# Strassen left factors for the down projection: sums formed in the FFN phase and kept in DRAM, factor splits shared with the plain tail, and a new prefetch pace

A Trainium2 kernel in Tile, reviewed for correctness before it was run.

## The reference

~~~python
import math
import jax, jax.numpy as jnp
from jax import lax
import numpy as np
D_MODEL = 2048
BATCH = 1
SEQ = 512
DEPTH = 1
HEAD_DIM = 128
N_HEADS_SB = 8
N_HEADS_DSA = 8
N_IDX_HEADS = 16
IDX_DIM = 64
TOPK_MAX = 256
D_FF = 5632
CONV_WIDTH = 3
N_BUCKETS = 32
MAX_DISTANCE = 128
Q_BLOCK = 128
EPS = 1e-6
W_SB = N_HEADS_SB * HEAD_DIM
W_DSA = N_HEADS_DSA * HEAD_DIM
IN_SIZES = (W_SB, W_SB, W_SB, W_DSA, W_DSA, W_DSA,
            N_IDX_HEADS * IDX_DIM, IDX_DIM, N_IDX_HEADS, D_MODEL, D_MODEL)
P_IN = 3 * W_SB + 3 * W_DSA + N_IDX_HEADS * IDX_DIM + IDX_DIM + N_IDX_HEADS + 2 * D_MODEL
kernel_name = 'hybrid_stickbreak_dsa_convffn_block'
def rms_norm(x, g):
    xf = x.astype(jnp.float32)
    y = xf * lax.rsqrt(jnp.mean(xf * xf, axis=-1, keepdims=True) + EPS)
    return (y * g.astype(jnp.float32)).astype(x.dtype)
def modulate(h, shift, scale):
    return h * (1.0 + scale[:, None, :]) + shift[:, None, :]
def split_columns(z):
    cuts, acc = [], 0
    for s in IN_SIZES[:-1]:
        acc += s
        cuts.append(acc)
    return jnp.split(z, cuts, axis=-1)
def rel_bucket(dist):
    n = jnp.maximum(dist, 0)
    max_exact = N_BUCKETS // 2
    nf = jnp.maximum(n, 1).astype(jnp.float32)
    large = max_exact + (jnp.log(nf / max_exact) / math.log(MAX_DISTANCE / max_exact)
                         * (N_BUCKETS - max_exact)).astype(jnp.int32)
    large = jnp.minimum(large, N_BUCKETS - 1)
    return jnp.where(n < max_exact, n, large)
def stick_breaking_attention(q, k, v):
    B, S, H, Dh = q.shape
    n_blk = S // Q_BLOCK
    kf = k.astype(jnp.float32)
    vf = v.astype(jnp.float32)
    key_pos = jnp.arange(S)
    scale = HEAD_DIM ** -0.5
    def block(i):
        start = i * Q_BLOCK
        qb = lax.dynamic_slice_in_dim(q, start, Q_BLOCK, axis=1).astype(jnp.float32)
        z = jnp.einsum('bqhd,bshd->bhqs', qb, kf) * scale
        q_pos = start + jnp.arange(Q_BLOCK)
        causal = key_pos[None, :] < q_pos[:, None]
        log_beta = jax.nn.log_sigmoid(z)
        log_keep = jnp.where(causal, jax.nn.log_sigmoid(-z), 0.0)
        suffix = lax.cumsum(log_keep, axis=3, reverse=True) - log_keep
        a = jnp.where(causal, jnp.exp(log_beta + suffix), 0.0)
        return jnp.einsum('bhqs,bshd->bqhd', a, vf)
    out = lax.map(block, jnp.arange(n_blk))
    return out.transpose(1, 0, 2, 3, 4).reshape(B, S, H * Dh).astype(q.dtype)
def indexer_sparse_attention(q, k, v, q_idx, k_idx, w_idx, rel_bias):
    B, S, H, Dh = q.shape
    n_blk = S // Q_BLOCK
    n_sel = min(TOPK_MAX, S // 4)
    kf = k.astype(jnp.float32)
    vf = v.astype(jnp.float32)
    kif = k_idx.astype(jnp.float32)
    key_pos = jnp.arange(S)
    scale = HEAD_DIM ** -0.5
    idx_scale = IDX_DIM ** -0.5
    gather = jax.vmap(lambda arr, ix: arr[ix])
    def block(i):
        start = i * Q_BLOCK
        q_pos = start + jnp.arange(Q_BLOCK)
        qi = lax.dynamic_slice_in_dim(q_idx, start, Q_BLOCK, axis=1).astype(jnp.float32)
        wi = lax.dynamic_slice_in_dim(w_idx, start, Q_BLOCK, axis=1).astype(jnp.float32)
        per_head = jax.nn.relu(jnp.einsum('bqhd,bsd->bqhs', qi, kif) * idx_scale)
        score = jnp.einsum('bqh,bqhs->bqs', wi, per_head)
        causal = key_pos[None, :] <= q_pos[:, None]
        score = jnp.where(causal[None], score, -jnp.inf)
        _, sel = lax.top_k(score, n_sel)
        valid = sel <= q_pos[None, :, None]
        k_sel = gather(kf, sel)
        v_sel = gather(vf, sel)
        qb = lax.dynamic_slice_in_dim(q, start, Q_BLOCK, axis=1).astype(jnp.float32)
        logits = jnp.einsum('bqhd,bqkhd->bhqk', qb, k_sel) * scale
        bias = rel_bias.astype(jnp.float32)[rel_bucket(q_pos[None, :, None] - sel)]
        logits = logits + bias.transpose(0, 3, 1, 2)
        logits = jnp.where(valid[:, None], logits, -jnp.inf)
        p = jax.nn.softmax(logits, axis=-1)
        return jnp.einsum('bhqk,bqkhd->bqhd', p, v_sel)
    out = lax.map(block, jnp.arange(n_blk))
    return out.transpose(1, 0, 2, 3, 4).reshape(B, S, H * Dh).astype(q.dtype)
def causal_dwconv(a, w, b):
    S = a.shape[1]
    ap = jnp.pad(a, ((0, 0), (CONV_WIDTH - 1, 0), (0, 0)))
    y = b
    for j in range(CONV_WIDTH):
        y = y + ap[:, j:j + S, :] * w[j]
    return y
def setup_inputs(seed: int = 0) -> dict:
    key = jax.random.key(seed)
    ks = jax.random.split(key, 20)
    f32 = jnp.float32
    def nrm(k, shape, fan_in):
        return jax.random.normal(k, shape, f32) * fan_in ** -0.5
    return {
        'x': jax.random.normal(ks[0], (BATCH, SEQ, D_MODEL), f32),
        'c': jax.random.normal(ks[1], (BATCH, D_MODEL), f32),
        'w_ada': 0.5 * nrm(ks[2], (DEPTH, D_MODEL, 6 * D_MODEL), D_MODEL),
        'b_ada': 0.01 * jax.random.normal(ks[3], (DEPTH, 6 * D_MODEL), f32),
        'g_mix': 1.0 + 0.05 * jax.random.normal(ks[4], (DEPTH, D_MODEL), f32),
        'w_in': nrm(ks[5], (DEPTH, D_MODEL, P_IN), D_MODEL),
        'w_o_sb': nrm(ks[6], (DEPTH, W_SB, D_MODEL), W_SB),
        'w_o_dsa': nrm(ks[7], (DEPTH, W_DSA, D_MODEL), W_DSA),
        'w_out': nrm(ks[8], (DEPTH, D_MODEL, D_MODEL), D_MODEL),
        'rel_bias': 0.5 * jax.random.normal(ks[9], (N_BUCKETS, N_HEADS_DSA), f32),
        'g_ffn': 1.0 + 0.05 * jax.random.normal(ks[10], (DEPTH, D_MODEL), f32),
        'w_gate': nrm(ks[11], (DEPTH, D_MODEL, D_FF), D_MODEL),
        'w_up': nrm(ks[12], (DEPTH, D_MODEL, D_FF), D_MODEL),
        'conv_w': nrm(ks[13], (DEPTH, CONV_WIDTH, D_FF), CONV_WIDTH),
        'conv_b': 0.01 * jax.random.normal(ks[14], (DEPTH, D_FF), f32),
        'w_down': nrm(ks[15], (DEPTH, D_FF, D_MODEL), D_FF),
        'g_final': 1.0 + 0.05 * jax.random.normal(ks[16], (D_MODEL,), f32),
    }
def reference(x, c, w_ada, b_ada, g_mix, w_in, w_o_sb, w_o_dsa, w_out, rel_bias,
              g_ffn, w_gate, w_up, conv_w, conv_b, w_down, g_final):
    B, S, _ = x.shape
    c_act = jax.nn.silu(c)
    for l in range(DEPTH):
        mod = c_act @ w_ada[l] + b_ada[l]
        sh1, sc1, gt1, sh2, sc2, gt2 = jnp.split(mod, 6, axis=-1)
        h = modulate(rms_norm(x, g_mix[l]), sh1, sc1)
        z = h @ w_in[l]
        (q_sb, k_sb, v_sb, q_ds, k_ds, v_ds, q_ix, k_ix, w_ix,
         gate_sb, gate_ds) = split_columns(z)
        hs = (B, S, N_HEADS_SB, HEAD_DIM)
        hd = (B, S, N_HEADS_DSA, HEAD_DIM)
        o_sb = stick_breaking_attention(q_sb.reshape(hs), k_sb.reshape(hs), v_sb.reshape(hs))
        o_ds = indexer_sparse_attention(
            q_ds.reshape(hd), k_ds.reshape(hd), v_ds.reshape(hd),
            q_ix.reshape(B, S, N_IDX_HEADS, IDX_DIM), k_ix,
            w_ix * (N_IDX_HEADS ** -0.5), rel_bias)
        merged = (jax.nn.sigmoid(gate_sb) * (o_sb @ w_o_sb[l])
                  + jax.nn.sigmoid(gate_ds) * (o_ds @ w_o_dsa[l]))
        x = x + gt1[:, None, :] * (merged @ w_out[l])
        h = modulate(rms_norm(x, g_ffn[l]), sh2, sc2)
        a = causal_dwconv(h @ w_gate[l], conv_w[l], conv_b[l])
        y = (jax.nn.silu(a) * (h @ w_up[l])) @ w_down[l]
        x = x + gt2[:, None, :] * y
    return rms_norm(x, g_final)
_drawn_inputs = setup_inputs
def setup_inputs(seed=0):
    import zlib
    import numpy as np
    out = dict(_drawn_inputs(seed))
    spreads = {}
    factors = {'b_ada': 5.336, 'g_mix': 5.743, 'rel_bias': 4.001, 'g_ffn': 3.661, 'conv_b': 25.533}
    for name, (base, spread) in spreads.items():
        noise = np.random.default_rng([zlib.crc32(name.encode()), seed]).standard_normal(out[name].shape)
        drawn = base * np.exp(spread * noise) if base else spread * noise
        out[name] = __import__('jax').numpy.asarray(drawn.astype(out[name].dtype))
    for name, factor in factors.items():
        out[name] = (out[name] * factor).astype(out[name].dtype)
    return out
~~~

## The kernel before

This version passed the check below.

Parts that the change does not touch are left out, as marked.

~~~python
import math
from contextlib import ExitStack
import numpy as np
import concourse.bass as bass
import concourse.tile as tile
from concourse import mybir
from concourse._compat import with_exitstack
from concourse.masks import make_identity
F32 = mybir.dt.float32
F32R = mybir.dt.float32r
AF = mybir.ActivationFunctionType
OP = mybir.AluOpType
S = 512
D = 2048
KT = D // 128
TT = S // 128
HD = 128
NH = 8
NIX = 16
DIX = 64
NSEL = 128
DFF = 5632
FT = DFF // 128
NB = 32
EPS = 1e-6
C_QSB, C_KSB, C_VSB = 0, 1024, 2048
C_QDS, C_KDS, C_VDS = 3072, 4096, 5120
C_QIX, C_KIX, C_GSB, C_GDS = 6144, 7168, 7248, 9296
SH1, SC1, GT1, SH2, SC2, GT2 = range(6)
FILL = -3.3e38
CAUSAL = -3.0e38
NEG = -1.0e30
TAB = 640
NSLOT = 63
AHEAD = 20
LEAD = 10
AHEAD = 10
SP0 = 22
GR = (1,2,2,2,2,2,2,2,1)
PLAIN = 4
DELAY = 3
IXY = 8
R0 = 1
R1 = 8
RT = 4
PD = 6
TKS = 0
TKN = 2
C0 = 2
RM = 1
ROOM = 3
ROOM2 = 5
DSF = 8
OP1 = 0
PW = 0
MPE = 'vvv'
MPF = 'vvv'
MPN = 3
DSK = 4
OSE = 'pppp'
MSE = 'vvvv'
PM = 'pppppv'
R1N = 4
HF = 1
SUP = 'vppp'
SUP1 = 'pppp'
SCE = 'vp'
S1E = 'pp'
HA = 2
CH = (8,8,6)
PA = 2
PB = 2
YE = 'vvvvn'
FR = 1
NS2 = 3
LC = 8
LC1 = 5
ADP = 'vvvvvvvvvvvvvvvv'
RF0 = 4
CAPS = (0,0,0,0,1,1,1,2,2,3,4,4,5,6,7,8)
PK = 10
SC0 = 4
LS = 8
L0 = 1
BY_DMA = 14
def bucket_table():
    d = 511 - np.arange(TAB)
    n = np.maximum(d, 0)
    half = NB // 2
    nf = np.maximum(n, 1).astype(np.float32)
    big = half + (np.log(nf / np.float32(half)) / np.float32(math.log(128 / half)) * np.float32(NB - half)).astype(np.int32)
    b = np.where(n < half, n, np.minimum(big, NB - 1))
    return (np.arange(NB)[:, None] == b[None, :]).astype(np.float32)
@with_exitstack
def block_kernel(ctx, tc, x, c, w_ada, b_ada, g_mix, w_in, w_o_sb, w_o_dsa, w_out, rel_bias,
                 g_ffn, w_gate, w_up, conv_w, conv_b, w_down, g_final, buckets, out, dbg=None):
    nc = tc.nc
    x, w_ada, w_in, w_o_sb, w_o_dsa, w_out = x[0], w_ada[0], w_in[0], w_o_sb[0], w_o_dsa[0], w_out[0]
    w_gate, w_up, conv_w, w_down, out = w_gate[0], w_up[0], conv_w[0], w_down[0], out[0]
    def pool(name, bufs, space=None):
        kw = {} if space is None else {"space": space}
        return ctx.enter_context(tc.tile_pool(name=name, bufs=bufs, **kw))
# ... lines 103 to 107 left out
    psum = pool("psum", 8, bass.MemoryType.PSUM)
    dram = pool("dram", 1, bass.MemoryType.DRAM)
    ctx.enter_context(tc.manual_schedule())
    def T(dt=F32):
        return slots.tile([128, 512], dt, tag="slot", name="slot")
    def ps():
        return psum.tile([128, 512], F32, tag="ps", name="ps")
    def dump(name, ap):
        if dbg is not None:
            dbg(name, ap)
    steps = []
# ... lines 119 to 132 left out
    def advance(q, n=1):
        while q and n > 0:
            try:
                next(q[0])
                n -= 1
            except StopIteration:
# ... lines 139 to 151 left out
    def is_seven(spec):
        return isinstance(spec[5], str) and spec[5][0:5] == "seven"
    def load(spec):
        w, k0, nk, c0, nn, kind = spec
        raw = wraw.tile([128, 1792], F32, tag="raw", name="raw")
        if is_seven(spec):
            b, wb = seven_blocks(raw, spec)
            for u in (2, 3) if kind == "seven by dma" else (0,):
                nc.sync.dma_start(b[:, :, u], wb[:, :, 1, 1])
            nc.sync.dma_start(b[:, :, 4:6], wb[:, :, 0])
            nc.sync.dma_start(b[:, :, 6], wb[:, :, 1, 0])
            return raw
        r = raw[:, 0:nk * nn]
        cols = c0 if isinstance(c0, tuple) else (c0,)
        m = nn // len(cols)
        for i, c in enumerate(cols):
            nc.sync.dma_start(r.rearrange("p (k n) -> p k n", n=nn)[:, :, m * i:m * (i + 1)],
                              w[128 * k0:128 * (k0 + nk), c:c + m].rearrange("(k p) n -> p k n", p=128))
        return r
    def loaded_sums(r, spec):
        if spec[5] == "seven by dma":
            b, wb = seven_blocks(r, spec)
            for u in range(2):
                nc.gpsimd.dma_start(b[:, :, 2 + u], wb[:, :, u, 1 - u], accum_op=OP.add)
    def sums_of(r, spec):
        if not is_seven(spec):
            return
        b, _ = seven_blocks(r, spec)
# ... lines 180 to 183 left out
    def convert(r, spec):
        nn, kind = spec[4], spec[5]
        h = wsp.tile([128, 1792], F32R, tag="wh", name="wh")
        l = wsp.tile([128, 1792], F32R, tag="wl", name="wl")
        if is_seven(spec):
            nc.scalar.copy(h, r)
            nc.vector.tensor_sub(l, r, h.bitcast(F32))
            return tuple(v.rearrange("p (q b c) -> p q b c", q=spec[2] // 2, b=7) for v in (h, l))
        h, l = h[:, 0:r.shape[1]], l[:, 0:r.shape[1]]
        nc.scalar.copy(h, r)
        if kind == "low later":
            lows.append(lambda: nc.vector.tensor_sub(l, r, h.bitcast(F32)))
# ... lines 196 to 198 left out
    def ahead():
        def loads(n):
            while len(raws) < min(n, len(units)):
                raws.append(load(units[len(raws)]))
        def sums(n):
            while len(summed_) < min(n, len(units)):
                k = len(summed_)
                sums_of(raws[k], units[k])
                summed_.append(k)
        while len(parts) < min(at[0] + 3, len(units)):
            n = len(parts)
            loads(n + 4)
            while len(added_) < min(n + 3, len(units)):
                loaded_sums(raws[len(added_)], units[len(added_)])
                added_.append(True)
            sums(n + 2)
            parts.append(convert(raws[n], units[n]))
            raws[n] = None
# ... lines 217 to 232 left out
    cv = const.tile([128, KT], F32, name="cv")
# ... lines 234 to 240 left out
    GROUPS = [(sum(GR[:i]), sum(GR[:i + 1])) for i in range(len(GR))]
# ... lines 242 to 245 left out
    def first_load(n):
        while len(first_raw) < min(n, len(first_cols)):
            k0, k1, k, nk = first_cols[len(first_raw)]
            raw = T().rearrange("p (k v n) -> p k v n", k=nk, v=2)
            for i in range(nk):
                nc.sync.dma_start(raw[:, i], wav2[:, k + i, SH1:SC1 + 1, 128 * k0:128 * k1])
            first_raw.append(raw)
    first_load(8)
    ident = const.tile([128, 128], F32, name="ident")
    make_identity(nc, ident)
    ones = const.tile([128, 128], F32, name="ones")
# ... lines 257 to 264 left out
    ones_r = const.tile([128, 128], F32R, name="ones_r")
    nc.vector.tensor_copy(ones_r, cst[:, 0:128])
    tri_r = const.tile([128, 128], F32R, name="tri_r")
    nc.vector.tensor_copy(tri_r, cst[:, 128:256])
    past_r = const.tile([128, 128], F32R, name="past_r")
    nc.vector.tensor_copy(past_r, cst[:, 256:384])
    ident_r = const.tile([128, 128], F32R, name="ident_r")
    nc.vector.tensor_copy(ident_r, ident)
    mask = const.tile([128, 1280], F32, name="mask")
# ... lines 274 to 277 left out
    c_act = const.tile([128, KT], F32, name="c_act")
    nc.scalar.activation(c_act, cv, AF.Silu)
    vecs = const.tile([128, 128], F32, name="vecs")
    pv = ps()
    nc.tensor.transpose(pv[:, 0:128], rows, ident)
    nc.vector.tensor_copy(vecs, pv[:, 0:128])
    def mm3(o, sh, sl, mh, ml, start, stop, skip=False):
        nc.tensor.matmul(o, lhsT=sh, rhs=mh, start=start, stop=False, skip_group_check=skip)
        nc.tensor.matmul(o, lhsT=sh, rhs=ml, start=False, stop=False, skip_group_check=skip)
        nc.tensor.matmul(o, lhsT=sl, rhs=mh, start=False, stop=stop, skip_group_check=skip)
    def proj_t(w, c0, nt, acts, done, k0=0, k1=KT, width=128, early=False, before=None):
        st = {}
        def go(h, l, kk, nk):
            if kk == k0:
                st["b"] = [ps() for _ in range(nt)]
            for k in range(kk, kk + nk):
                ah, al = acts[k]
                for n in range(nt):
                    c = slice(n * width, (n + 1) * width)
                    mm3(st["b"][n][0:width, :], h[:, k - kk, c], l[:, k - kk, c], ah, al, k == k0, k == k1 - 1)
            if kk + nk == k1:
                done(st["b"])
        for kk in range(k0, k1, 4):
            nk = min(4, k1 - kk)
            if before is not None:
                F(lambda kk=kk: before(kk))
            U(w, kk, nk, c0, nt * width, lambda h, l, kk=kk, nk=nk: go(h, l, kk, nk), early)
    def proj_n(w, c0, acts, done):
        st = {}
        def go(h, l, kk):
            if kk == 0:
                st["b"] = [ps() for _ in range(2)]
            for k in range(kk, kk + 4):
                ah, al = acts[k]
                for t in range(TT):
                    s = slice(128 * t, 128 * (t + 1))
                    o = st["b"][t // 2][:, 256 * (t % 2):256 * (t % 2) + 256]
                    mm3(o, ah[:, s], al[:, s], h[:, k - kk, :], l[:, k - kk, :], k == 0 and t % 2 == 0, k == KT - 1 and t % 2 == 1, True)
            if kk + 4 == KT:
                done(st["b"])
        for kk in range(0, KT, 4):
            U(w, kk, 4, c0, 256, lambda h, l, kk=kk: go(h, l, kk))
    PRODUCTS = {"L": ((6, 0), (4, 1), (0, 2), (5, 6), (2, 3), (1, 4), (3, 5))}
    PRODUCTS["R"] = tuple((b, a) for a, b in PRODUCTS["L"])
    ROOMS = {"L": (6, 0, 5, 2, 3, 1, 4), "R": (6, 0, 5, 1, 3, 2, 4)}
    def room_of(banks, i):
        return banks[i // 2][:, 256 * (i % 2):256 * (i % 2) + 256]
    def right_sums(f0, f1, engines="ppvv"):
        t12, t34 = T(), T()
        a, b = slice(0, 256), slice(256, 512)
        e1, e3, e2, e4 = (nc.gpsimd if e == "p" else nc.vector for e in engines)
        e1.tensor_sub(t12[:, a], f1[:, b], f1[:, a])
        e3.tensor_sub(t34[:, a], f0[:, b], f1[:, b])
        e2.tensor_sub(t12[:, b], t12[:, a], f0[:, b])
        e4.tensor_add(t34[:, b], f0[:, a], t12[:, b])
        return t12, t34
    def right_parts(f0, f1, t12, t34, put, engines="vvv"):
        a, b = slice(0, 256), slice(256, 512)
        one = T(F32R)
        nc.scalar.copy(one[:, a], f1[:, a])
        nc.vector.tensor_sub(one[:, b], f1[:, a], one[:, a].bitcast(F32))
        res = [(one[:, a], one[:, b])]
        for t, e in zip((f0, t12, t34), engines):
            h, l = T(F32R), T(F32R)
            nc.scalar.copy(h, t)
            (nc.gpsimd if e == "p" else nc.vector).tensor_sub(l, t, h.bitcast(F32))
            res += [(h[:, a], l[:, a]), (h[:, b], l[:, b])]
        put.append(res)
    def right_factors(f0, f1, put):
        right_parts(f0, f1, *right_sums(f0, f1), put)
    def seven_products(banks, left, right, first, last, form="L"):
        of_bank = [r // 2 for r in ROOMS[form]]
        for i, (a, b) in enumerate(PRODUCTS[form]):
            mm3(room_of(banks, ROOMS[form][i]), *left(a), *right[b], first and of_bank[i] not in of_bank[:i],
                last and of_bank[i] not in of_bank[i + 1:], True)
    def plain_products(banks, h, l, act, last):
        ah, al = act
        for i, u, t in ((0, 0, 0), (5, 0, 1), (2, 1, 0), (7, 1, 1)):
            c, s = slice(128 * u, 128 * u + 128), slice(256 * t, 256 * t + 256)
            mm3(room_of(banks, i), h[:, c], l[:, c], ah[:, s], al[:, s], False, last, True)
    def combine(banks, each=None, mixed=False):
        c0, c1, w = T(), T(), T()
        a, b = slice(0, 256), slice(256, 512)
        def two(x):
            return x.rearrange("p (u c) -> p u c", u=2)
        def twice(x):
# ... lines 364 to 392 left out
    def proj_seven(ws, factors, before=None, k1=KT, plain=None, k2=None, by_dma=False):
# ... lines 394 to 408 left out
        for k0 in range(0, k1, 4):
            if before is not None:
                F(lambda k0=k0: before(k0))
            for i, (w, c0, _) in enumerate(ws):
                if k0 < k2:
                    US(w, k0, c0, lambda h, l, i=i, k0=k0: go(h, l, i, k0), by_dma)
                else:
                    U(w, k0, 4, c0, 256, lambda h, l, i=i, k0=k0: go_plain(h, l, i, k0))
    def split(src, scale=1.0):
        h, l = T(F32R), T(F32R)
        nc.scalar.activation(h, src, AF.Copy, scale=scale)
# ... lines 420 to 427 left out
    modv = const.tile([128, 96], F32, name="modv")
    def adas():
        todo = [(v, 512 * g, k) for v in (GT1, SC2, SH2, GT2) for g in range(4) for k in range(KT)]
        raw, ends = [], []
        def get(n):
            while len(raw) < min(n, len(todo)):
                v, c0, k = todo[len(raw)]
# ... lines 435 to 455 left out
    def gate2_rows(c0, acc):
# ... lines 457 to 464 left out
        gt2_d.append(dram.tile([128, 512], F32, name=f"gt2_{len(gt2_d)}"))
# ... lines 466 to 474 left out
    smix = const.tile([128, KT], F32, name="smix")
    sffn = const.tile([128, KT], F32, name="sffn")
    def rstd_of(ssq, n):
        m = small.tile([128, n], F32, tag="rs", name="rs_m")
        nc.vector.tensor_scalar(m, ssq, 1.0 / D, EPS, op0=OP.mult, op1=OP.add)
        sq = small.tile([128, n], F32, tag="rs", name="rs_q")
        nc.scalar.activation(sq, m, AF.Sqrt)
        y = small.tile([128, n], F32, tag="rs", name="rs_y")
        nc.vector.reciprocal(y, sq)
        u = small.tile([128, n], F32, tag="rs", name="rs_u")
# ... lines 485 to 487 left out
        r = small.tile([128, n], F32, tag="rs", name="rs_r")
# ... lines 489 to 523 left out
    def first_norm():
        nc.scalar.preload_act_table_set("sqrt_and_others")
        ssq = const.tile([128, TT, 4], F32, name="ssq")
        for g in range(4):
# ... lines 528 to 530 left out
            if g == 3:
                ss1 = const.tile([128, TT], F32, name="ss1")
# ... lines 533 to 550 left out
    ON_PE = (4,)
# ... lines 552 to 618 left out
    FIRST = []
# ... lines 620 to 654 left out
    def spill(d1):
        for d in range(len(xT_d), min(d1, len(xr))):
            xT_d.append(dram.tile([128, 512], F32, name=f"xT{d}"))
# ... lines 658 to 705 left out
    def indexer():
# ... lines 707 to 729 left out
        wq = const.tile([128, TT, NIX], F32, name="wq")
# ... lines 731 to 761 left out
    def top_keys(i, score):
        n = 128 * (i + 1)
        for k in range(NSEL // 8):
            m8 = small.tile([128, 8], F32, tag="m8", name="m8")
# ... lines 766 to 773 left out
    def distances():
        rb_s = const.tile([NB, NH], F32, name="rb_s")
        nc.sync.dma_start(rb_s, rel_bias)
        rev_d = dram.tile([NH, TAB], F32, name="rev_d")
# ... lines 778 to 791 left out
        for hd in range(NH):
            sk = dram.tile([128, TAB + 1], F32, name=f"skew{hd}")
# ... lines 794 to 801 left out
    WIDTH = (512, 512, 256)
# ... lines 803 to 809 left out
    def pv_mm(v, ah, al):
# ... lines 811 to 816 left out
        od = dram.tile([128, 512], F32, name=f"o{len(o_d)}")
# ... lines 818 to 860 left out
    def ds_head(q, k, v, hd):
# ... lines 862 to 873 left out
        for i in range(TT):
# ... lines 875 to 879 left out
            mx = small.tile([128, 1], F32, tag="sm", name="mx")
            nc.vector.tensor_tensor_reduce(out=bm, in0=p[:, 0:n], in1=bm, scale=1.0, scalar=CAUSAL,
                                           op0=OP.add, op1=OP.max, accum_out=mx)
            nx = small.tile([128, 1], F32, tag="sm", name="nx")
            nc.vector.tensor_scalar(nx, mx, -1.0, None, op0=OP.mult)
            sm = small.tile([128, 1], F32, tag="sm", name="sum")
            nc.scalar.activation(bm, bm, AF.Exp, bias=nx, accum_out=sm)
            sums.append(sm)
        for i, sm in enumerate(sums):
            bm = seg(bms, 3 - i)
            rc = small.tile([128, 1], F32, tag="sm", name="rc")
# ... lines 891 to 934 left out
    def gate_done(tiles, n):
        for u, p in enumerate(tiles):
            t = T()
            nc.scalar.activation(t, p, AF.Sigmoid)
            sg_d[n + u] = dram.tile([128, 512], F32, name=f"sg{n + u}")
# ... lines 940 to 963 left out
    def hidden_rest(k0):
        while len(rf) < min(KT // 2, k0 // 2 + 4):
            advance(side)
        if len(rf) == KT // 2:
# ... lines 968 to 977 left out
    def head_outputs(n0):
        raw = []
        def get():
            if len(raw) < NH:
                raw.append(T())
                nc.sync.dma_start(raw[-1], o_d[n0 + len(raw) - 1])
        get()
        get()
        yield
        for n in range(NH):
            oh[n0 + n] = split(raw[n])
            raw[n] = None
            get()
            if n % 2:
                yield
# ... lines 993 to 1002 left out
    def gated_outputs(ps_, n, second):
        ys = [sig.pop(n + u + KT * second) for u in range(2)]
        for y, p in zip(ys, ps_):
            nc.vector.tensor_mul(y, p, y)
        if not second:
            mg[n:n + 2] = ys
            return
        yield
        for u, y in enumerate(ys):
            nc.vector.tensor_add(mg[n + u], mg[n + u], y)
        done[0] += 1
        yield
    room = [ROOM]
    def merged():
        while len(mf) < KT // 2:
            if len(mf) < min(done[0], room[0]):
                i = 2 * len(mf)
                sums = right_sums(mg[i], mg[i + 1], MSE)
                yield
                right_parts(mg[i], mg[i + 1], *sums, mf)
                mg[i:i + 2] = [None, None]
            yield
    class Outputs:
        def __init__(self, n0):
            self.n0 = n0
        def __getitem__(self, k):
            while self.n0 + k not in oh:
                advance(side)
            return oh[self.n0 + k]
# ... lines 1032 to 1047 left out
    def merge_end():
        nc.vector.scalar_tensor_tensor(sffn, modv[:, SC2 * KT:SC2 * KT + KT], 1.0, vecs[:, 112:128], op0=OP.add, op1=OP.mult)
        oh.clear()
        drain(front)
# ... lines 1052 to 1055 left out
    KEEP = 12
# ... lines 1057 to 1061 left out
    def residual(y, xt, d):
        nc.vector.scalar_tensor_tensor(y, y, modv[:, GT1 * KT + d:GT1 * KT + d + 1], xt, op0=OP.mult, op1=OP.add)
        x1T.append(y)
    def out_rest(ys, xt, n0):
        for u, y in enumerate(ys):
            residual(y, xt[u], n0 + u)
        yield
        for d, y in enumerate(ys, n0):
# ... lines 1070 to 1075 left out
            if d < KEEP:
                x1T_d.append(dram.tile([128, 512], F32, name=f"x1T{d}"))
# ... lines 1078 to 1093 left out
    def merged_rest(k0):
        while len(mf) < min(KT // 2, k0 // 2 + 2):
            advance(side)
    def x1_back(k0):
# ... lines 1098 to 1116 left out
    cvec = const.tile([128, 176], F32, name="cvec")
    def row_copies():
# ... lines 1119 to 1127 left out
        def copies(k, copy=nc.scalar.copy):
            for p, n, t in pend[0:k]:
                a = T()
                copy(a, p)
                x1_d[t, n] = dram.tile([128, 512], F32, name=f"x1_{t}_{n}")
                nc.sync.dma_start(x1_d[t, n], a)
            del pend[0:k]
        return copies, rows
    def second_norm(pb, rows, copies):
        def sums(i):
            for t in range(TT):
                nc.tensor.matmul(pb[:, TT * i + t:TT * i + t + 1], lhsT=sqs[i][:, 128 * t:128 * (t + 1)], rhs=ones[:, 0:1], start=True, stop=True)
        sums(0)
        rows(1)
        sums(1)
        rows(2)
        copies(C0, nc.vector.tensor_copy)
        sums(2)
        copies(1)
        rows(2)
        n = len(sqs)
        ss2 = const.tile([128, TT], F32, name="ss2")
        nc.vector.tensor_reduce(out=ss2, in_=pb[:, 0:TT * n].rearrange("p (i t) -> p t i", t=TT), op=OP.add, axis=mybir.AxisListType.X)
        r2 = rstd_of(ss2, TT)
        nc.scalar.preload_act_table_set("silu_and_others")
        copies(2)
        pb2, rb2 = spread(r2, True)
        h2_gen.append(factors_two(pb2, rb2, rows, copies))
        next(h2_gen[0])
        mf.clear()
    h2_gen = []
    def factors_two(pb2, rb2, rows, copies):
        us, ts = {}, {}
        def scale(m, engines):
            us[m] = T(), T()
            for i, (u, e) in enumerate(zip(us[m], engines)):
                (nc.gpsimd if e == "p" else nc.vector).tensor_mul(u, x1T[2 * m + i], rb2)
        def shift(m):
            for d, u in enumerate(us[m], 2 * m):
                nc.scalar.activation(u, u, AF.Identity, scale=sffn[:, d:d + 1], bias=modv[:, SH2 * KT + d:SH2 * KT + d + 1])
        us[0] = T(), T()
        nc.scalar.copy(rb2, pb2)
        for d, u in enumerate(us[0]):
            nc.vector.tensor_mul(u, x1T[d], pb2)
            nc.vector.tensor_scalar(u, u, sffn[:, d:d + 1], modv[:, SH2 * KT + d:SH2 * KT + d + 1], op0=OP.mult, op1=OP.add)
        scale(1, S1E)
        rows(R1N)
        ts[0] = right_sums(*us[0], "vvvv")
        right_parts(*us.pop(0), *ts.pop(0), h2)
        shift(1)
        copies(R1N)
        ts[1] = right_sums(*us[1], SUP1)
        scale(2, SCE)
        yield
        for m in range(1, KT // 2):
            right_parts(*us.pop(m), *ts.pop(m), h2)
            if m + 1 < KT // 2:
                shift(m + 1)
                ts[m + 1] = right_sums(*us[m + 1], SUP)
            if m + 2 < KT // 2:
                scale(m + 2, SCE)
# ... lines 1189 to 1194 left out
    def h2_ahead(k0):
        while len(h2) < min(KT // 2, k0 // 2 + HA):
            next(h2_gen[0])
        if k0 == 0 and HF:
            front.append(h2_gen[0])
    def conv_vectors():
        crow = T()[:, 0:256].rearrange("p (u a) -> p u a", u=2)
        cwv = conv_w.rearrange("j (a p) -> (j a) p", p=128)
        nc.sync.dma_start(crow[:, 0, :], cwv[0:128])
        nc.sync.dma_start(crow[0:4, 1, :], cwv[128:132])
        nc.sync.dma_start(crow[4:48, 1, :], conv_b[0].rearrange("(a p) -> a p", p=128))
        for _ in range(8):
            yield
        pv = ps()
        nc.tensor.transpose(pv[:, 0:128], crow[:, 0, :], ident)
        nc.tensor.transpose(pv[:, 128:176], crow[0:48, 1, :], ident[0:48, 0:48])
        nc.vector.tensor_copy(cvec, pv[:, 0:176])
    g_d = {}
    def conv(tiles, f0, put):
        ws = [[cvec[:, j * FT + f0 + u:j * FT + f0 + u + 1] for j in range(4)] for u in range(2)]
        for p, (_, _, w2, b) in zip(tiles, ws):
            put.append(T())
            nc.scalar.activation(put[-1], p, AF.Identity, scale=w2, bias=b)
        yield
        for a, p, (w0, w1, _, _) in zip(put, tiles, ws):
            nc.vector.scalar_tensor_tensor(a[:, 1:512], p[:, 0:511], w1, a[:, 1:512], op0=OP.mult, op1=OP.add)
            nc.vector.scalar_tensor_tensor(a[:, 2:512], p[:, 0:510], w0, a[:, 2:512], op0=OP.mult, op1=OP.add)
        yield
        for a in put:
            nc.scalar.activation(a, a, AF.Silu)
    def gate_up(f0):
        st = {}
        def g_done(banks):
            st["a"] = []
            front.append(conv(combine(banks), f0, st["a"]))
        def u_done(banks):
            front.append(gated(combine(banks)))
        def gated(ups):
            ts = st.pop("a")
            for t, p in zip(ts, ups):
                nc.vector.tensor_mul(t, t, p)
            yield
            for u, t in enumerate(ts):
                g_d[f0 + u] = dram.tile([128, 512], F32, name=f"g{f0 + u}")
                nc.sync.dma_start(g_d[f0 + u], t)
            yield
        return (w_gate, 128 * f0, g_done), (w_up, 128 * f0, u_done)
    def h2_end(k0):
        if k0 == 0:
            next(left_gen[0])
        h2[0:k0 // 2] = [None] * (k0 // 2)
        left_ahead(L0 * k0 // 4)
    ffn = [gate_up(f0) for f0 in range(0, FT, 2)]
    proj_seven(ffn[0], h2, h2_ahead)
    for n, (g, u) in enumerate(ffn[1:-2]):
        proj_seven([g], h2, by_dma=n >= BY_DMA)
        proj_seven([u], h2, by_dma=n >= BY_DMA)
    for i in range(2):
        proj_seven([ffn[-2 + i][0]], h2, by_dma=True)
    def left_start(k0):
        if k0 == LS:
            left_gen.append(left_factors())
            next(left_gen[0])
    proj_seven([ffn[-2][1]], h2, left_start, by_dma=True)
    proj_seven([ffn[-1][1]], h2, h2_end, by_dma=True)
    acc = {}
    ssf = const.tile([128, TT, 4], F32, name="ssf")
    gfb, gt2b, x1n = [], [], {}
    HOLD = 3
    def residuals(n, early=True):
        gt2b.append(T())
        nc.sync.dma_start(gt2b[n], gt2_d[n])
        gfb.append(T())
        nc.sync.dma_start(gfb[n], rows_of(g_final[512 * n:512 * (n + 1)]))
        for t in range(TT):
            s = T()
            nc.sync.dma_start(s, sum_d[t, n])
            x1n[t, n] = T()
            nc.sync.dma_start(x1n[t, n], x1_d[t, n])
# ... lines 1274 to 1280 left out
    def finish(t):
        part = small.tile([128, 1], F32, tag="sm", name="part")
        nc.vector.tensor_reduce(out=part, in_=ssf[:, t, 0:3], op=OP.add, axis=mybir.AxisListType.X)
        nc.vector.tensor_scalar(part, part, 1.0 / D, EPS, op0=OP.mult, op1=OP.add)
        yield
        last = ssf[:, t, 3:4]
        sq = small.tile([128, 1], F32, tag="sm", name="sq")
        nc.scalar.activation(sq, last, AF.Sqrt, scale=1.0 / D, bias=part)
        m = small.tile([128, 1], F32, tag="sm", name="m")
        nc.vector.scalar_tensor_tensor(m, last, 1.0 / D, part, op0=OP.mult, op1=OP.add)
        r = small.tile([128, 1], F32, tag="sm", name="r")
        nc.vector.reciprocal(r, sq)
        nc.vector.scalar_tensor_tensor(m, r, m, r, op0=OP.mult, op1=OP.mult)
        nc.vector.tensor_scalar(m, m, -0.5, 1.5, op0=OP.mult, op1=OP.add)
        nc.vector.tensor_mul(r, r, m)
        for n in (3, 0, 2, 1):
            y = acc[t, n]
            if n == 3:
                nc.vector.scalar_tensor_tensor(y, y, r, gfb[n], op0=OP.mult, op1=OP.mult)
            elif n == 1 and t == TT - 1:
                nc.vector.tensor_scalar(y, y, r, None, op0=OP.mult)
            else:
# ... lines 1303 to 1308 left out
    def y_parts(ys, n):
        def on(e):
            return nc.gpsimd if e == "p" else nc.vector
        def sums(t, y):
            acc[t, n] = y
            on(YE[0]).tensor_add(y, y, sums_n.pop((t, n)))
# ... lines 1315 to 1317 left out
            on(YE[2]).tensor_add(y, y, x1n.pop((t, n)))
        def squares(t, y):
            junk = T()
            nc.scalar.activation(junk, y, AF.Square, accum_out=ssf[:, t, n:n + 1])
        def scaled(t, y):
            on(YE[3]).tensor_mul(y, y, gfb[n])
        ops = (sums, gated, added, squares, scaled)
        for k in range(len(ops) + 1):
            if k > 0 or YE[4] == "y":
                yield
            for p in (1, 0):
                if 0 <= k - p < len(ops):
                    for t in (2 * p, 2 * p + 1):
                        ops[k - p](t, ys[t])
        yield
    def y_rest(t, n):
        a = acc[t, n]
        nc.vector.tensor_add(a, a, x1n.pop((t, n)))
        junk = T()
        nc.scalar.activation(junk, a, AF.Square, accum_out=ssf[:, t, n:n + 1])
        if n < 3:
            nc.gpsimd.tensor_mul(a, a, gfb[n])
    CHUNKS = [(sum(CH[:i]), sum(CH[:i + 1])) for i in range(len(CH))]
    NP = sum(CH)
    lf, left_gen, sum_d = [], [], {}
    def left_factors():
        raw, sums = [], []
        def get():
            if len(raw) < NP:
                raw.append((T(), T()))
                for u in range(2):
                    nc.sync.dma_start(raw[-1][u], g_d[2 * len(raw) - 2 + u])
        def add():
            m = len(sums)
            if m == NP:
                return
            g0, g1 = (g.rearrange("k (p s c) -> k p s c", p=2, s=2) for g in raw[m])
            a11, a21, a12, a22 = g1[:, :, 0], g1[:, :, 1], g0[:, :, 0], g0[:, :, 1]
            s12, s34 = T(), T()
            t1, t2, t3, t4 = (v[:, 256 * i:256 * (i + 1)].rearrange("k (p c) -> k p c", p=2) for v in (s12, s34) for i in range(2))
            nc.vector.tensor_sub(t1, a21, a11)
            nc.vector.tensor_sub(t2, t1, a22)
            nc.vector.tensor_sub(t3, a22, a21)
            nc.vector.tensor_add(t4, a12, t2)
            sums.append((s12, s34))
        starts, ends_ = [c[0] for c in CHUNKS], [c[1] for c in CHUNKS]
        for m in range(NP):
            if m in starts:
                get()
                get()
                yield
                add()
                yield
            g0, g1 = raw[m]
            one = T(F32R).rearrange("k (v p c) -> k v p c", v=2, p=2)
            a11 = g1.rearrange("k (p s c) -> k p s c", p=2, s=2)[:, :, 0]
            nc.scalar.copy(one[:, 0], a11)
            nc.vector.tensor_sub(one[:, 1], a11, one[:, 0].bitcast(F32))
            hl = []
            for v in (g0,) + sums[m]:
                hl.append((T(F32R), T(F32R)))
                nc.scalar.copy(hl[-1][0], v)
                nc.vector.tensor_sub(hl[-1][1], v, hl[-1][0].bitcast(F32))
            raw[m] = None
            if m + 2 not in ends_ and m + 1 not in ends_:
                get()
            if m + 1 not in ends_:
                add()
            res = []
            for p in range(2):
                f = [(one[:, 0, p], one[:, 1, p])]
                f += [tuple(v[:, 256 * p + 128 * i:256 * p + 128 * (i + 1)] for v in hl[0]) for i in range(2)]
                for x in hl[1:]:
                    f += [tuple(v[:, 256 * i + 128 * p:256 * i + 128 * (p + 1)] for v in x) for i in range(2)]
                res.append(f)
            lf.append(res)
            yield
    def left_ahead(n):
        while len(lf) < min(n, NP):
            next(left_gen[0])
    N2 = NS2
    LASTN = (3, 3, N2 - 1)
    def down_chunk(i, n):
        m0, m1 = CHUNKS[i]
        st = {}
        def summed():
            for p in range(2):
                e = st.pop(p)
                combine_right(*e)
                if i == 2:
                    st["y"] = st.get("y", ()) + tuple(e[0:2])
                    continue
                for t, y in enumerate(e[0:2], 2 * p):
                    if i == 0:
                        sum_d[t, n] = dram.tile([128, 512], F32, name=f"sum_{t}_{n}")
                        nc.sync.dma_start(sum_d[t, n], y)
                    else:
                        nc.gpsimd.dma_start(sum_d[t, n], y, accum_op=OP.add)
                del e
                yield
            if i == 2:
                yield from y_parts(st["y"], n)
        def go(h, l, m):
            if m == m0:
                st["b"] = [[ps() for _ in range(4)] for _ in range(2)]
            left_ahead(m + 1)
            if i == 2 and m == m0:
                back.append(residuals(n, False))
            right = [(h[:, 0, b], l[:, 0, b]) for b in range(7)]
            for p in range(2):
                banks = st["b"][p]
                seven_products(banks, lambda a: lf[m][p][a], right, m == m0, m == m1 - 1, "R")
                if m == m1 - 1:
                    st[p] = leave(banks)
                    st["b"][p] = banks = None
            if m == m1 - 1:
                front.append(summed())
            gone = m + 1 if n == LASTN[i] else m0
            if i < 2 and n == 3 and m < m0 + 2:
                next(left_gen[0])
            elif len(lf) < min(m + LC1, gone + LC, m1 if n < LASTN[i] else NP):
                left_ahead(len(lf) + 1)
        for m in range(m0, m1):
            if i == 2 and n == N2 - 1:
                F(lambda m=m: plain_ahead(m - m0))
            UR(w_down, 2 * m, 512 * n, lambda h, l, m=m: go(h, l, m))
    gsp, graw = {}, {}
    F0 = 2 * (CH[0] + CH[1])
    def plain_ahead(k):
        g_ahead(F0 + PA * k // 2 - PB)
    def g_ahead(n):
        for f in range(F0, min(n + 3, FT)):
            if f not in graw:
                graw[f] = T()
                nc.sync.dma_start(graw[f], g_d[f])
        for f in range(F0, min(n + 1, FT)):
            if f not in gsp:
                gsp[f] = split(graw[f])
    banks = {}
    held, last = [], []
    PN = range(N2, 4)
    STEP = 2 // len(PN)
    def down(h, l, f):
        g_ahead(f + STEP + 1)
        if f == F0:
            for n in PN:
                back.append(residuals(n))
                for t in range(TT):
                    banks[t, n] = ps()
        held.append((h, l, f))
        if FT - HOLD * STEP <= f < FT - STEP:
            return
        if f == FT - STEP:
            drain(front)
        for t in range(TT):
            for n in PN:
                for wh, wl, ff in held:
                    for k in range(STEP):
                        gh, gl = gsp[ff + k]
                        s = slice(128 * t, 128 * (t + 1))
                        c = slice(512 * (n - N2), 512 * (n - N2 + 1))
                        mm3(banks[t, n], gh[:, s], gl[:, s], wh[:, k, c], wl[:, k, c], ff + k == F0, ff + k == FT - 1)
                if f == FT - STEP:
                    y_done(banks[t, n], t, n)
                    y_rest(t, n)
            if f == FT - STEP:
                for _ in finish(t):
                    pass
        held.clear()
    for i in range(3):
        for n in range(LASTN[i] + 1):
            if (i, n) == (2, 0):
                F(lambda: nc.scalar.preload_act_table_set("sqrt_and_others"))
                F(lambda: rate.__setitem__(slice(0, 2), [1, FR]))
            down_chunk(i, n)
    for f in range(F0, FT, STEP):
        U(w_down, f, STEP, 512 * N2, 512 * len(PN), lambda h, l, f=f: down(h, l, f))
    run()
_INS = ['x', 'c', 'w_ada', 'b_ada', 'g_mix', 'w_in', 'w_o_sb', 'w_o_dsa', 'w_out', 'rel_bias', 'g_ffn',
        'w_gate', 'w_up', 'conv_w', 'conv_b', 'w_down', 'g_final']
def kernel(**inputs):
    import concourse.bacc as _bacc
    from concourse.bass_utils import run_bass_kernel_spmd as _run
    nc = _bacc.Bacc("TRN2", target_bir_lowering=False, num_devices=1)
    arrays = {f"in_{n}_dram": np.ascontiguousarray(inputs[n]) for n in _INS}
    arrays["in_buckets_dram"] = bucket_table()
    args = [nc.dram_tensor(n, a.shape, mybir.dt.from_np(a.dtype), kind="ExternalInput").ap() for n, a in arrays.items()]
    args.append(nc.dram_tensor("out_0_dram", (1, S, D), F32, kind="ExternalOutput").ap())
# ... lines 1506 to 1510 left out
~~~

## The change

The left-hand Strassen sums of each gated FFN pair are now formed as soon as the pair is ready, while it is still in SBUF, and stored to DRAM next to the pair itself. The down projection then loads the pair and its two sum tiles and only has to split them into high and low float32r parts. For the last chunk the splits of the raw pair are kept and reused by the plain tail, which no longer reloads and splits the same data. The prefetch bounds are replaced by a simple pace tied to the passes of each chunk.

~~~diff
--- before.py
+++ after.py
@@ -67,15 +67,11 @@
 SCE = 'vp'
 S1E = 'pp'
 HA = 2
 CH = (8,8,6)
-PA = 2
-PB = 2
 YE = 'vvvvn'
 FR = 1
 NS2 = 3
-LC = 8
-LC1 = 5
 ADP = 'vvvvvvvvvvvvvvvv'
 RF0 = 4
 CAPS = (0,0,0,0,1,1,1,2,2,3,4,4,5,6,7,8)
 PK = 10
@@ -1221,8 +1217,21 @@
             nc.vector.scalar_tensor_tensor(a[:, 2:512], p[:, 0:510], w0, a[:, 2:512], op0=OP.mult, op1=OP.add)
         yield
         for a in put:
             nc.scalar.activation(a, a, AF.Silu)
+    s_d = {}
+    def left_sums(m, g0, g1):
+        g0, g1 = (g.rearrange("k (p s c) -> k p s c", p=2, s=2) for g in (g0, g1))
+        a11, a21, a12, a22 = g1[:, :, 0], g1[:, :, 1], g0[:, :, 0], g0[:, :, 1]
+        s12, s34 = T(), T()
+        t1, t2, t3, t4 = (v[:, 256 * i:256 * (i + 1)].rearrange("k (p c) -> k p c", p=2) for v in (s12, s34) for i in range(2))
+        nc.vector.tensor_sub(t1, a21, a11)
+        nc.vector.tensor_sub(t2, t1, a22)
+        nc.vector.tensor_sub(t3, a22, a21)
+        nc.vector.tensor_add(t4, a12, t2)
+        for i, v in enumerate((s12, s34)):
+            s_d[m, i] = dram.tile([128, 512], F32, name=f"s{m}_{i}")
+            nc.sync.dma_start(s_d[m, i], v)
     def gate_up(f0):
         st = {}
         def g_done(banks):
             st["a"] = []
@@ -1236,13 +1245,12 @@
             yield
             for u, t in enumerate(ts):
                 g_d[f0 + u] = dram.tile([128, 512], F32, name=f"g{f0 + u}")
                 nc.sync.dma_start(g_d[f0 + u], t)
+            left_sums(f0 // 2, *ts)
             yield
         return (w_gate, 128 * f0, g_done), (w_up, 128 * f0, u_done)
     def h2_end(k0):
-        if k0 == 0:
-            next(left_gen[0])
         h2[0:k0 // 2] = [None] * (k0 // 2)
         left_ahead(L0 * k0 // 4)
     ffn = [gate_up(f0) for f0 in range(0, FT, 2)]
     proj_seven(ffn[0], h2, h2_ahead)
@@ -1338,52 +1346,48 @@
         if n < 3:
             nc.gpsimd.tensor_mul(a, a, gfb[n])
     CHUNKS = [(sum(CH[:i]), sum(CH[:i + 1])) for i in range(len(CH))]
     NP = sum(CH)
-    lf, left_gen, sum_d = [], [], {}
+    lf, left_gen, sum_d, gsp = [], [], {}, {}
     def left_factors():
-        raw, sums = [], []
+        raw = []
         def get():
-            if len(raw) < NP:
-                raw.append((T(), T()))
-                for u in range(2):
-                    nc.sync.dma_start(raw[-1][u], g_d[2 * len(raw) - 2 + u])
-        def add():
-            m = len(sums)
+            m = len(raw)
             if m == NP:
                 return
-            g0, g1 = (g.rearrange("k (p s c) -> k p s c", p=2, s=2) for g in raw[m])
-            a11, a21, a12, a22 = g1[:, :, 0], g1[:, :, 1], g0[:, :, 0], g0[:, :, 1]
-            s12, s34 = T(), T()
-            t1, t2, t3, t4 = (v[:, 256 * i:256 * (i + 1)].rearrange("k (p c) -> k p c", p=2) for v in (s12, s34) for i in range(2))
-            nc.vector.tensor_sub(t1, a21, a11)
-            nc.vector.tensor_sub(t2, t1, a22)
-            nc.vector.tensor_sub(t3, a22, a21)
-            nc.vector.tensor_add(t4, a12, t2)
-            sums.append((s12, s34))
-        starts, ends_ = [c[0] for c in CHUNKS], [c[1] for c in CHUNKS]
+            g0, g1, s12, s34 = (T() for _ in range(4))
+            nc.sync.dma_start(g0, g_d[2 * m])
+            if m >= CHUNKS[2][0]:
+                nc.sync.dma_start(g1, g_d[2 * m + 1])
+            else:
+                nc.sync.dma_start(*(g.rearrange("k (p s c) -> k p s c", p=2, s=2)[:, :, 0] for g in (g1, g_d[2 * m + 1])))
+            nc.sync.dma_start(s12, s_d[m, 0])
+            nc.sync.dma_start(s34, s_d[m, 1])
+            raw.append((g0, g1, s12, s34))
+        def halves(g1, s):
+            one = T(F32R).rearrange("k (v p c) -> k v p c", v=2, p=2)
+            a = g1.rearrange("k (p s c) -> k p s c", p=2, s=2)[:, :, s]
+            nc.scalar.copy(one[:, 0], a)
+            nc.vector.tensor_sub(one[:, 1], a, one[:, 0].bitcast(F32))
+            return one
+        get()
+        yield
         for m in range(NP):
-            if m in starts:
-                get()
-                get()
-                yield
-                add()
-                yield
-            g0, g1 = raw[m]
-            one = T(F32R).rearrange("k (v p c) -> k v p c", v=2, p=2)
-            a11 = g1.rearrange("k (p s c) -> k p s c", p=2, s=2)[:, :, 0]
-            nc.scalar.copy(one[:, 0], a11)
-            nc.vector.tensor_sub(one[:, 1], a11, one[:, 0].bitcast(F32))
+            g0, g1, s12, s34 = raw[m]
+            one = halves(g1, 0)
             hl = []
-            for v in (g0,) + sums[m]:
+            for v in (g0, s12, s34):
                 hl.append((T(F32R), T(F32R)))
                 nc.scalar.copy(hl[-1][0], v)
                 nc.vector.tensor_sub(hl[-1][1], v, hl[-1][0].bitcast(F32))
+            if m >= CHUNKS[2][0]:
+                two = halves(g1, 1)
+                for t in range(TT):
+                    gsp[2 * m, t] = tuple(v[:, 128 * t:128 * (t + 1)] for v in hl[0])
+                    gsp[2 * m + 1, t] = tuple((two if t % 2 else one)[:, v, t // 2] for v in range(2))
             raw[m] = None
-            if m + 2 not in ends_ and m + 1 not in ends_:
-                get()
-            if m + 1 not in ends_:
-                add()
+            del g0, g1, s12, s34, v
+            get()
             res = []
             for p in range(2):
                 f = [(one[:, 0, p], one[:, 1, p])]
                 f += [tuple(v[:, 256 * p + 128 * i:256 * p + 128 * (i + 1)] for v in hl[0]) for i in range(2)]
@@ -1431,35 +1435,20 @@
                     st[p] = leave(banks)
                     st["b"][p] = banks = None
             if m == m1 - 1:
                 front.append(summed())
-            gone = m + 1 if n == LASTN[i] else m0
-            if i < 2 and n == 3 and m < m0 + 2:
-                next(left_gen[0])
-            elif len(lf) < min(m + LC1, gone + LC, m1 if n < LASTN[i] else NP):
-                left_ahead(len(lf) + 1)
+            if n == LASTN[i] and i < 2:
+                left_ahead(m1 + (m - m0 + 1) * 5 // 8)
+            elif n == 0:
+                left_ahead(min(m1, m + 4 if i == 0 else m0 + 5 + (m - m0 + 2) // 2))
         for m in range(m0, m1):
-            if i == 2 and n == N2 - 1:
-                F(lambda m=m: plain_ahead(m - m0))
             UR(w_down, 2 * m, 512 * n, lambda h, l, m=m: go(h, l, m))
-    gsp, graw = {}, {}
     F0 = 2 * (CH[0] + CH[1])
-    def plain_ahead(k):
-        g_ahead(F0 + PA * k // 2 - PB)
-    def g_ahead(n):
-        for f in range(F0, min(n + 3, FT)):
-            if f not in graw:
-                graw[f] = T()
-                nc.sync.dma_start(graw[f], g_d[f])
-        for f in range(F0, min(n + 1, FT)):
-            if f not in gsp:
-                gsp[f] = split(graw[f])
     banks = {}
     held, last = [], []
     PN = range(N2, 4)
     STEP = 2 // len(PN)
     def down(h, l, f):
-        g_ahead(f + STEP + 1)
         if f == F0:
             for n in PN:
                 back.append(residuals(n))
                 for t in range(TT):
@@ -1472,12 +1461,11 @@
         for t in range(TT):
             for n in PN:
                 for wh, wl, ff in held:
                     for k in range(STEP):
-                        gh, gl = gsp[ff + k]
-                        s = slice(128 * t, 128 * (t + 1))
+                        gh, gl = gsp[ff + k, t]
                         c = slice(512 * (n - N2), 512 * (n - N2 + 1))
-                        mm3(banks[t, n], gh[:, s], gl[:, s], wh[:, k, c], wl[:, k, c], ff + k == F0, ff + k == FT - 1)
+                        mm3(banks[t, n], gh, gl, wh[:, k, c], wl[:, k, c], ff + k == F0, ff + k == FT - 1)
                 if f == FT - STEP:
                     y_done(banks[t, n], t, n)
                     y_rest(t, n)
             if f == FT - STEP:
~~~

## The check

The check is the build for the chip, then a run in the instruction-level simulator with its race detector on. The run must end, and the outputs must be finite and agree with the reference within bounds. The ways it can end:

A. it passes
B. a data race: two accesses to the same memory (SBUF, PSUM or DRAM) that nothing orders, a PSUM bank conflict among them
C. a semaphore race: a wait that different increments can meet, or an increment or clear that is not ordered with a wait and can change what the wait sees
D. deadlock or hang: instructions wait on each other for ever, whether the build finds the cycle, the simulator stops, or the run times out
E. NaN or inf turns up in an output or on the way
F. wrong values: finite, but they differ from the reference by more than the check allows
G. a read of memory that was never written or still holds another tile's data, or an access out of bounds
H. the build refuses the kernel: no space, an operand or instruction that the hardware rules do not allow, or a check of the builder such as low-precision accumulation
I. the chip stops the program with an error

## The review, before the run

**Indices and layout.** `left_sums` uses the old view `k (p s c)` and the same four vector operations. `ts` is passed in the order `g0, g1`, matching `g_d[2m]`, `g_d[2m+1]`. Token block `t` equals `2p+s`, so `(two if t % 2 else one)[:, v, t // 2]` picks the right half. `hl[0]` at `128*t` gives (high, low) for the even row. Safe.

**Uninitialised reads.** For `m < 16` only the `s=0` half of `g1` is loaded. The only reader is `halves(g1, 0)`, which reads that half. From `m >= 16` all of `g1` is loaded before `halves(g1, 1)`. Safe.

**DRAM ordering.** `s_d` and `g_d` are Tile tiles with distinct names, so store-to-load order is tracked. The last `gated` step runs long before `get()` asks for pair 21. Safe.

**Generator steps.** One `next` in `left_start` performs the first `get()`, and each later `next` appends one factor. The two extra steps of the old version are removed at all their call sites. `del ... v` is legal because `v` is bound by the loop. Safe.

**FFN slots.** `h2` holds 8 × 7 = 56 tiles. `left_sums` adds two short-lived tiles once the combine tiles are done, so a normal iteration stays within 63. `left_start` asks for four tiles, as before, and the last up pass frees `h2` tiles on PE. Acceptable.

**Slots in chunks 0 and 1.** A factor costs 7 tiles: `one` plus three pairs. Eight cost 56. The old code avoided loads across a chunk end (`m + 2 not in ends_`). The new `get()` is unconditional, so the next chunk's first pair sits there with 4 tiles, giving 60.

At the end of a pass `leave(banks)` needs tiles for both `p`. Its body is not shown; `combine` uses three, and `e[0:2]` being a slice implies at least three. That is 66 against `NSLOT = 63`. The second `leave` must wait until `p=0` is combined and stored. That may resolve if the other work can run ahead.

**Slots in chunk 2, the least trusted place.** Each factor now has `two` as well, so 8 tiles. `left_ahead` reaches 22 at `m=16` of pass 0, giving 6 × 8 = 48, all held through passes 0 and 1.

- `residuals(n, False)` takes `gt2b`, `gfb`, four `s` and four `x1n`: 10 tiles.
- Pass 0 leaves four `acc[t, 0]` tiles that live until `finish`.
- Before `leave` in pass 1: 48 + 4 + 10 = 62. The first `leave` wants three and the second three more: 68.

Nothing can give slots back:
- The factors wait for the pass-2 matmuls.
- Those matmuls need the eight PSUM banks that pass 1 still holds until `leave` has read them.
- The residual tiles wait for the `y` tiles that `leave` starts.
- `acc` waits for the end.

Reordering ready work cannot break that cycle. Even counting only the four final `y` tiles, the need is 66.

The old version at the same point had 42 + 4 + 10 + 6 = 62. `plain_ahead(0)` then added one load and reached exactly 63, which suggests the count is right. Dropping the later reload and split of `g` saves slots only after this peak.

The uncertainty is the hidden pace of the `back` queue. If most of `residuals(1)` is issued after `leave`, the peak is lower and pass 2 frees four tiles per pair.

**PSUM.** Bank use and start flags are unchanged. The tail still starts at `F0` and stops at `FT - 1`.

**Numerics.** The sums are the same fp32 operations with an exact DRAM round trip. The high/low split is the same, so the values should not move.

Chances: A 23%, B 2%, C 1%, D 65%, E 1%, F 3%, G 2%, H 3%, I 0%.

Forecast: D

## The result

The version deadlocked.

~~~text
DeadlockException: Deadlock detected!
Tile slot_27367 (needed by I-27373, InstTensorCopy from kernel.py::378) is waiting for a slot of tag 'slot' (without tag= or offset=, a tile's tag is its name) of pool 'slots' (bufs=63); all of that tag's slots are held by slot_26565, slot_26568, slot_26569, slot_26572, slot_26573, slot_26576, slot_26577, slot_26643, slot_26646, slot_26647, slot_26650, slot_26651, slot_26654, slot_26655, slot_26721, slot_26724, slot_26725, slot_26728, slot_26729, slot_26732, slot_26733, slot_26873, slot_26876, slot_26877, slot_26880, slot_26881, slot_26884, slot_26885, slot_26965, slot_26968, slot_26969, slot_ [cut]
Tile ps_27428 (needed by I-27447, InstMatmult from kernel.py::281) is waiting for a slot of tag 'ps' (without tag= or offset=, a tile's tag is its name) of pool 'psum' (bufs=8); all of that tag's slots are held by ps_26824, ps_26827, ps_26828, ps_26829, ps_26830, ps_27427, ps_27429, ps_27430.
If the tiles on a line above must be live at the same time, raise bufs= for their tag or give some of them another tag.
  line 1494, in kernel: with tile.TileContext(nc) as tc:
~~~

## The repair

A later version passed the same check. Against the failing version:

~~~diff
--- before.py
+++ after.py
@@ -1342,57 +1342,69 @@
         a = acc[t, n]
         nc.vector.tensor_add(a, a, x1n.pop((t, n)))
         junk = T()
         nc.scalar.activation(junk, a, AF.Square, accum_out=ssf[:, t, n:n + 1])
         if n < 3:
             nc.gpsimd.tensor_mul(a, a, gfb[n])
     CHUNKS = [(sum(CH[:i]), sum(CH[:i + 1])) for i in range(len(CH))]
     NP = sum(CH)
     lf, left_gen, sum_d, gsp = [], [], {}, {}
+    def half_load(g1, m, s):
+        nc.sync.dma_start(*(g.rearrange("k (p s c) -> k p s c", p=2, s=2)[:, :, s] for g in (g1, g_d[2 * m + 1])))
+    def half_parts(g1, s):
+        one = T(F32R).rearrange("k (v p c) -> k v p c", v=2, p=2)
+        a = g1.rearrange("k (p s c) -> k p s c", p=2, s=2)[:, :, s]
+        nc.scalar.copy(one[:, 0], a)
+        nc.vector.tensor_sub(one[:, 1], a, one[:, 0].bitcast(F32))
+        return one
+    others = []
+    def others_ahead(n):
+        while len(others) < min(n + 1, CH[2]):
+            others.append(T())
+            half_load(others[-1], CHUNKS[2][0] + len(others) - 1, 1)
+        for k in range(min(n, CH[2])):
+            if others[k] is not None:
+                two, others[k] = half_parts(others[k], 1), None
+                for p in range(2):
+                    gsp[2 * (CHUNKS[2][0] + k) + 1, 2 * p + 1] = two[:, 0, p], two[:, 1, p]
     def left_factors():
         raw = []
         def get():
             m = len(raw)
             if m == NP:
                 return
             g0, g1, s12, s34 = (T() for _ in range(4))
             nc.sync.dma_start(g0, g_d[2 * m])
-            if m >= CHUNKS[2][0]:
-                nc.sync.dma_start(g1, g_d[2 * m + 1])
-            else:
-                nc.sync.dma_start(*(g.rearrange("k (p s c) -> k p s c", p=2, s=2)[:, :, 0] for g in (g1, g_d[2 * m + 1])))
+            half_load(g1, m, 0)
             nc.sync.dma_start(s12, s_d[m, 0])
             nc.sync.dma_start(s34, s_d[m, 1])
             raw.append((g0, g1, s12, s34))
-        def halves(g1, s):
-            one = T(F32R).rearrange("k (v p c) -> k v p c", v=2, p=2)
-            a = g1.rearrange("k (p s c) -> k p s c", p=2, s=2)[:, :, s]
-            nc.scalar.copy(one[:, 0], a)
-            nc.vector.tensor_sub(one[:, 1], a, one[:, 0].bitcast(F32))
-            return one
-        get()
-        yield
+        starts = [c[0] for c in CHUNKS]
         for m in range(NP):
+            if m in starts:
+                get()
+                yield
             g0, g1, s12, s34 = raw[m]
-            one = halves(g1, 0)
+            one = half_parts(g1, 0)
             hl = []
             for v in (g0, s12, s34):
                 hl.append((T(F32R), T(F32R)))
                 nc.scalar.copy(hl[-1][0], v)
                 nc.vector.tensor_sub(hl[-1][1], v, hl[-1][0].bitcast(F32))
             if m >= CHUNKS[2][0]:
-                two = halves(g1, 1)
                 for t in range(TT):
                     gsp[2 * m, t] = tuple(v[:, 128 * t:128 * (t + 1)] for v in hl[0])
-                    gsp[2 * m + 1, t] = tuple((two if t % 2 else one)[:, v, t // 2] for v in range(2))
+                for p in range(2):
+                    gsp[2 * m + 1, 2 * p] = one[:, 0, p], one[:, 1, p]
             raw[m] = None
             del g0, g1, s12, s34, v
-            get()
+            if m + 1 not in starts:
+                get()
             res = []
             for p in range(2):
                 f = [(one[:, 0, p], one[:, 1, p])]
                 f += [tuple(v[:, 256 * p + 128 * i:256 * p + 128 * (i + 1)] for v in hl[0]) for i in range(2)]
                 for x in hl[1:]:
                     f += [tuple(v[:, 256 * i + 128 * p:256 * i + 128 * (p + 1)] for v in x) for i in range(2)]
                 res.append(f)
             lf.append(res)
             yield
@@ -1431,30 +1443,36 @@
             for p in range(2):
                 banks = st["b"][p]
                 seven_products(banks, lambda a: lf[m][p][a], right, m == m0, m == m1 - 1, "R")
                 if m == m1 - 1:
                     st[p] = leave(banks)
                     st["b"][p] = banks = None
             if m == m1 - 1:
                 front.append(summed())
             if n == LASTN[i] and i < 2:
-                left_ahead(m1 + (m - m0 + 1) * 5 // 8)
+                if m == m0:
+                    next(left_gen[0])
+                else:
+                    left_ahead(m1 + (m - m0 + 1) * 5 // 8)
             elif n == 0:
                 left_ahead(min(m1, m + 4 if i == 0 else m0 + 5 + (m - m0 + 2) // 2))
         for m in range(m0, m1):
+            if i == 2 and n == N2 - 1:
+                F(lambda m=m: others_ahead(m - m0))
             UR(w_down, 2 * m, 512 * n, lambda h, l, m=m: go(h, l, m))
     F0 = 2 * (CH[0] + CH[1])
     banks = {}
     held, last = [], []
     PN = range(N2, 4)
     STEP = 2 // len(PN)
     def down(h, l, f):
         if f == F0:
+            others_ahead(CH[2])
             for n in PN:
                 back.append(residuals(n))
                 for t in range(TT):
                     banks[t, n] = ps()
         held.append((h, l, f))
         if FT - HOLD * STEP <= f < FT - STEP:
             return
         if f == FT - STEP:
             drain(front)
~~~

## Which parts matter

Each of these was run through the same check:

- only the part of the repair at lines 1351 to 1351 (from `def left_factors():`) of the failing version: deadlocked, as before
- only the part of the repair at lines 1440 to 1440 (from `left_ahead(m1 + (m - m0 + 1) * 5 // 8)`) of the failing version: deadlocked, as before
- the repair without its part at lines 1359 to 1362 (from `if m >= CHUNKS[2][0]:`) of the failing version: passed the check
- the repair without its part at lines 1440 to 1440 (from `left_ahead(m1 + (m - m0 + 1) * 5 // 8)`) of the failing version: passed the check

## Why

The fault is in `left_factors`: the old guard `if m + 2 not in ends_ and m + 1 not in ends_:` is gone, and `get()` now runs after every factor. Once the last factor of a chunk is split, the four tiles `g0, g1, s12, s34` of the next chunk's first pair take slots. They cannot be used up before this chunk's last pass.

**Where it stopped.** The numbers in the message place it.
- The held slots come in groups: 26565, 26568, 26569, 26572, 26573, 26576, 26577. That is `one` and three pairs, with two numbers between for the copy and the subtract. Nothing is held at 26580, where `two` would stand, so the four complete groups belong to pairs below 16.
- Banks 26823 to 26830 fit one pass's eight banks. Then 42 matmuls (2 × 7 × 3) take 26831 to 26872, and the fourth group starts at 26873.
- Three groups before the pass and one after its first step match only chunk 0, pass `n = 0`. `h2_end` makes three factors (`L0 * k0 // 4` at `k0 = 12`), and `left_ahead(min(m1, m + 4 ...))` makes the fourth at `m = 0`.

**The count.** By `m = 4` eight factors exist: 8 × 7 = 56 slots. The last `get()` loads pair 8, which makes 60. At `m = 7`, `leave(banks)` for `p = 0` starts to empty its banks. Three of those four banks (26823, 26825, 26826) have been given back and 26824 has not. With one slot per emptied bank this is 60 + 3 = 63. The next copy, I-27373, finds no slot.

**The cycle, in code order.**
1. The factor and pair-8 tiles are written first.
2. The waiting copy in `leave` comes next.
3. After it come the matmuls of pass 1. Their bank order under form "R" is 3, 0, 2, 1. Hence 27430, 27427 and 27429 are held, and 27428 waits behind 26824 and the four `p = 1` banks.
4. The factors are read until pass `n = 3`, and pair 8 is split only there, at `m = 1`. So the copy waits for tiles whose last readers come later, and those readers wait for banks that the copy must empty.

The PSUM line of the message is the other half of the same cycle, not a second shortage.

**The repair.** By the count above, the effective lines are `if m + 1 not in starts:` before `get()`, with `if m in starts:` doing the load when the generator turns to the next chunk's first pair, in the current chunk's last pass. At the failing point the four slots are then free, which leaves 56 plus what `leave` needs. This removes the cause; the pool keeps its 63 slots.

**The runs of parts.**
- The helpers at line 1351 alone still deadlock. They are definitions, not a cure.
- The `next(left_gen[0])` branch at line 1440 alone still deadlocks, and the repair without it passes. In the repair it moves only the time of the load.
- The repair without the change at lines 1359 to 1362 passes, so loading half or all of `g1` does not matter.

**Not settled.** The `starts` guard alone was not run. Nor was the repair without `others_ahead`, which makes the `two` tiles later. Those tiles exist only from pair 16 on, so they have no part in the printed deadlock. Whether they would cause another in chunk 2 is open. The holder list is cut and the body of `leave` is left out. So pair 8's four slots are counted from the code, the copy at line 378 is placed in `leave` by its number, and the three tiles `leave` holds are inferred from the three freed banks.

## On a chip

The tool stopped in the build, while slots were being given out, so no program was shown to reach a chip. The cycle is a real shortage of SBUF slots in this order of work rather than a strictness of the checker. The Trainium skill's page on debugging hangs names an unsatisfiable set of dependencies as a cause of kernel hangs, but no such run is shown.

## The review in hindsight

The forecast of D was right, and the review had the real cause in hand: "The new `get()` is unconditional, so the next chunk's first pair sits there with 4 tiles, giving 60." It then let the place go with "That may resolve if the other work can run ahead" and put its trust-least mark on chunk 2.

The step not checked was what could run ahead. The review's own test for chunk 2, that factors wait for later matmuls and those need the banks `leave` still holds, applies unchanged to chunk 0, pass 0. There `if n == LASTN[i] and i < 2:` shows that pair 8 is not split before pass 3. The factors are read again in passes 1 to 3, so neither the 56 nor the 4 can come back.

The first `leave` was taken as three tiles, which fits 63 exactly. Its body is left out, so the fourth need could not be read. The chunk 2 count was never tested, because the build stopped earlier. The line that old slot use "reached exactly 63, which suggests the count is right" was weak support, not proof, and no run shown tests it.

## What to carry to other kernels

When a rewrite drops a guard on a prefetch at a chunk boundary, count the slots held at the end of the first pass, not only at the place where the new code is largest. For each tile loaded early, find the line that uses it up; if that line comes after a step that needs slots of the same tag, and cannot run until that step has run, the tile counts in full. When a deadlock names both a slot pool and PSUM, look for one cycle through the copies that empty the banks before treating them as two shortages.
